# A change to a kernel

A Trainium2 kernel in raw Bass. Each change is traced through the code before it is run; then its result is given, and at the end why.

## The inputs

From the reference program:

~~~python
D_MODEL = 1024
BATCH = 1
SEQ = 512
DEPTH = 2
N_MIXERS = 2
N_POOL_LAYERS = (DEPTH + N_MIXERS - 1) // N_MIXERS
N_MLA_LAYERS = DEPTH // N_MIXERS
EXPAND = 2
POOL_WIDTH = EXPAND * D_MODEL
POOL_WINDOWS = (2, 4, 8, 16)
N_POOL_GROUPS = len(POOL_WINDOWS)
POOL_GROUP = POOL_WIDTH // N_POOL_GROUPS
N_HEADS = 16
QK_NOPE_DIM = 128
QK_ROPE_DIM = 64
QK_HEAD_DIM = QK_NOPE_DIM + QK_ROPE_DIM
V_HEAD_DIM = 128
Q_LORA_RANK = 384
KV_LORA_RANK = 256
MLA_WIDTH = N_HEADS * V_HEAD_DIM
MLA_IN_WIDTH = Q_LORA_RANK + KV_LORA_RANK + QK_ROPE_DIM + MLA_WIDTH
ROPE_THETA = 10000.0
Q_BLOCK = 128
EPS = 1e-6
DEPTH_2 = 1
CHUNK = 64
SGU_CHUNK = 128
HEAD_DIM = 64
D_ATTN = D_MODEL // 2
N_ATTN_HEADS = D_ATTN // HEAD_DIM
D_SGU = D_MODEL // 2
SGU_GROUP_DIM = 64
N_SGU_GROUPS = D_SGU // SGU_GROUP_DIM
D_MIX = D_ATTN + D_SGU
D_IN = 3 * D_ATTN + N_ATTN_HEADS + 2 * D_SGU
D_FF = -(-8 * D_MODEL // (3 * 256)) * 256
_drawn_inputs = setup_inputs
def setup_inputs(seed=0):
    out = dict(first_inputs(seed))
    for name, value in second_inputs(seed + 1).items():
        if name != "x":
            out[name + "_2"] = value
    return out
def setup_inputs(seed=0):
    import zlib
    import numpy as np
    out = dict(_drawn_inputs(seed))
    spreads = {}
    factors = {'pool_norm': 3.101,
     'pool_scale': 4.881,
     'mla_norm': 8.0,
     'mla_q_norm': 8.0,
     'mla_kv_norm': 8.0,
     'sgu_ln_g_2': 5.489,
     'sgu_ln_b_2': 32.084}
    for name, (base, spread) in spreads.items():
        noise = np.random.default_rng([zlib.crc32(name.encode()), seed]).standard_normal(out[name].shape)
        drawn = base * np.exp(spread * noise) if base else spread * noise
        out[name] = __import__('jax').numpy.asarray(drawn.astype(out[name].dtype))
    for name, factor in factors.items():
        out[name] = (out[name] * factor).astype(out[name].dtype)
    return out
~~~

## The kernel

This version passes the check below. Parts that the changes do not touch are left out, as marked.

~~~python
from contextlib import ExitStack
import numpy as np
import concourse.bass as bass
from concourse import mybir
P = 128
S = 512
NB = S // P
D = 1024
DC = D // P
POOL_W = 2048
WINDOWS = (2, 4, 8, 16)
PAD = max(WINDOWS)
PC = POOL_W // P
PG = PC // len(WINDOWS)
HEADS, NOPE, ROPE, VD = 16, 128, 64, 128
HALF = ROPE // 2
QC, KC = 384 // P, 256 // P
LC = QC + KC
MLA_SCALE = float(NOPE + ROPE) ** -0.5
GH = P // HALF
GROUPS = HEADS // GH
FOX_HEADS, FOX_D = 8, 64
FOX_PAIRS = FOX_HEADS // 2
D_ATTN = FOX_HEADS * FOX_D
SGU_G, SGU_D = 8, 64
D_SGU = SGU_G * SGU_D
AC = D_ATTN // P
SC = D_SGU // P
SGU_HALF = 64
FF = 2816
FC = FF // P
# ... lines 32 to 37 left out
TWO_PI = 6.283185307179586
TWO_PI_PARTS = (6.28125, 0.0019340515136718750, 1.2556659146e-06)
ROUNDER = 12582912.0
# ... lines 41 to 44 left out
N_COLUMNS = sum(n for _, n in COLUMN_SIZES)
TILE_SIZES = (("pool_u", PC), ("pool_z", PC), ("pool_group", PC * PG // 8), ("pool_out", PC), ("mla_in", LC + 2 + PC),
              ("heads", 5 * GROUPS), ("mla_out", PC), ("mix_qk", 9), ("mix_v", 4), ("mix_z", 8),
              ("mix_out", DC), ("ffn_up", 2 * FC), ("ffn_down", FC))
TILE = {name: sum(n for _, n in TILE_SIZES[:i]) for i, (name, _) in enumerate(TILE_SIZES)}
# ... lines 50 to 55 stand in the diff
UNITS = [(kind, g, j) for g in range(GROUPS) for tile in GROUP_TILES for kind, j in tile]
UNIT = {u: i for i, u in enumerate(UNITS)}
CHUNKS_OF = {"k": KC, "q": QC, "rope": QC}
def unit_place(kind, j):
    for i, tile in enumerate(GROUP_TILES):
        if (kind, j) in tile:
            before = tile[:tile.index((kind, j))]
            return i, 0 if kind == "v" else sum(CHUNKS_OF[k] for k, _ in before)
def sweep(engine, n, tail=0, first=0):
    turn_1, turns = max(1, -(-first // RING)), (n - tail) // RING
    done = min(turn_1 * RING, n)
    for unit in range(first, done):
        yield 0, unit
    if turns > turn_1 + 1:
        with engine.Fori(turn_1, turns) as turn:
            for j in range(RING):
                yield turn, j
        done = turns * RING
    for unit in range(done, n):
        yield 0, unit
def starts(turn, j, n):
    return isinstance(turn, int) and j < n
class NormSemaphores:
    def __init__(self, sem, stage, before, common):
        self.before = before
        self.mean, self.prepared, self.inv = common
        self.x_ready = sem(f"{stage}_x_ready") if stage != "pool" else None
        self.xg_hi = sem(f"{stage}_xg_hi") if stage != "final" else None
        self.xg_lo = sem(f"{stage}_xg_lo") if stage != "final" else None
# ... lines 85 to 94 left out
        self.weighted = sem(f"{kind}_weighted")
        self.out = sem(f"{kind}_out")
def build(nc, x_in, stream, columns, counts_in, positions, rows_in, w_s, spill, out):
# ... lines 98 to 102 left out
    with ctx:
        def sem(name):
            return ctx.enter_context(nc.semaphore(name))
        def sb(name, shape, dtype=f32):
            return ctx.enter_context(nc.sbuf_tensor(name, shape, dtype))
        def place(kib, name, shape, dtype=f32):
            with ExitStack() as s:
                if kib:
                    s.enter_context(nc.sbuf_tensor(f"below_{name}", [P, int(kib * 256)], f32))
                return s.enter_context(nc.sbuf_tensor(name, shape, dtype))
        def plain(ap):
            return ap.bitcast(f32)
        raw = sb("raw", [P, RAW, 1024])
        w_hi = sb("w_hi", [P, RING, 1024], f32r)
        w_lo = sb("w_lo", [P, RING, 1024], f32r)
# ... lines 118 to 126 left out
        inv = sb("inv", [P, S])
# ... lines 128 to 145 left out
        pooled_hi, pooled_lo = (place(80 + 32 * i, f"pooled_{i}", [P, PC, S], f32r) for i in range(2))
        pool_sq, pool_sqsum = place(144, "pool_sq", [P, 2, S]), place(148, "pool_sqsum", [P, S])
# ... lines 148 to 164 stand in the diff
        rope_q = place(108, "rope_q", [P, 2, GH, S], f32r)
# ... lines 166 to 175 left out
        ln_g, ln_b = place(72, "ln_g", [P, D_SGU]), place(74, "ln_b", [P, D_SGU])
# ... lines 177 to 194 left out
        ffn_sq, ffn_sqsum = place(136, "ffn_sq", [P, 2, S]), place(140, "ffn_sqsum", [P, S])
# ... lines 196 to 201 stand in the diff
            at = COLUMNS[name] + k
            return cols[:, at:at + 1]
        tile_loaded = [sem(f"tile_loaded_{i}") for i in range(RAW)]
        tile_hi, tile_lo, tile_used = sem("tile_hi"), sem("tile_lo"), sem("tile_used")
        cols_in, small_in, ln_in = sem("cols_in"), sem("small_in"), sem("ln_in")
# ... lines 207 to 209 left out
        norm = {n: NormSemaphores(sem, n, before, common)
# ... lines 211 to 215 left out
        z_silu = sem("z_silu")
# ... lines 217 to 224 stand in the diff
        lat_ready, lat_hi_done, lat_lo_done = sem("lat_ready"), sem("lat_hi_done"), sem("lat_lo_done")
        rope_k_ready, rope_k_hi_done, rope_k_lo_done = sem("rope_k_ready"), sem("rope_k_hi_done"), sem("rope_k_lo_done")
        mz_silu = sem("mz_silu")
        x_spilled, x_back = sem("x_spilled"), sem("x_back")
        unit_done, unit_hi, unit_evac = sem("unit_done"), sem("unit_hi"), sem("unit_evac")
        turned, turned_hi_done, turned_lo_done, rope_q_in = sem("turned"), sem("turned_hi_done"), sem("turned_lo_done"), sem("rope_q_in")
        mla, fox = HeadSemaphores(sem, "mla_head"), HeadSemaphores(sem, "fox_head")
# ... lines 232 to 244 left out
        branch_t, sgu_hi_done, sgu_lo_done = sem("branch_t"), sem("sgu_hi_done"), sem("sgu_lo_done")
# ... lines 246 to 251 stand in the diff
        def ends_tile(u):
            return GROUP_TILES[unit_place(u[0], u[2])[0]][-1] == (u[0], u[2])
        def wait_unit(engine, u):
            if ends_tile(u):
                engine.wait_ge(tile_used, unit_tile(u) + 1)
            else:
                engine.wait_ge(unit_done, sum(not ends_tile(o) for o in UNITS[:UNIT[u] + 1]))
# ... lines 259 to 292 left out
        def _(pool):
# ... lines 294 to 299 left out
            pool.affine_select(out=mask[:], in_=mask[:], compare_op=ALU.is_ge, fill=MASKED, base=0,
# ... lines 301 to 310 stand in the diff
            def settle(instruction):
                own[0] += 1
                instruction.then_inc(asteps, 1)
                act.wait_ge(asteps, own[0])
            def split_tile(stage, turn, j):
                t = TILE[stage] + j + AHEAD
                if isinstance(turn, int) and t >= N_TILES:
                    return
                act.wait_ge(tile_loaded[t % RAW], turn * (16 * RING // RAW) + 16 * (t // RAW + 1))
                if not starts(turn, t, RING):
                    act.wait_ge(tile_used, turn * RING + (t - RING + 1))
                act.activation(w_hi[:, t % RING, :], raw[:, t % RAW, :], ACT.Copy).then_inc(tile_hi, 1)
            def norm_in_chunk(n, k, xg, sq, sqsum, gain, loaded=None):
                if loaded:
                    act.wait_ge(loaded[k // 2], 16)
                else:
                    act.wait_ge(n.x_ready, k + 1)
                act.activation(xg[:, k, :], x[:, k, :], ACT.Copy, scale=gain(k)).then_inc(n.xg_hi, 1)
                if k >= 3:
                    act.wait_ge(n.summed, k - 2)
                act.activation(sq[:, k % 2, :] if k else sqsum[:], x[:, k, :], ACT.Square).then_inc(n.squared, 1)
            def norm_in(*norm_and_memory):
                for k in range(DC):
                    norm_in_chunk(norm_and_memory[0], k, *norm_and_memory[1:])
# ... lines 335 to 339 left out
            act.dma_start(b_f[:], rows_in[:, 0:FOX_HEADS]).then_inc(small_in, 16)
# ... lines 341 to 345 left out
            for n in range(PC):
                split_tile("pool_u", 0, n)
                if n == 0:
                    norm_root(norm["pool"])
                else:
                    act.wait_ge(pooled_ready, n)
# ... lines 352 to 390 stand in the diff
                if u == 0:
                    norm_root(norm["mla"])
                if 1 <= u <= LC:
                    act.wait_ge(mla_evac, u)
                    act.activation(lat_sq[:, u - 1, :], lat[:, u - 1, :], ACT.Square).then_inc(lat_squared, 1)
                if u == LC + 2:
                    for i in range(2):
                        act.wait_ge(lat_prepared, i + 1)
                        act.activation(lat_sqsum[:, i, :], lat_sqsum[:, i, :], ACT.Sqrt).then_inc(lat_inv, 1)
                    act.wait_ge(rope_k_ready, 1)
                    act.activation(rope_k_hi[:], rope_a[:], ACT.Copy).then_inc(rope_k_hi_done, 1)
# ... lines 402 to 443 left out
            def transposed_high(s, h, target):
                if h:
                    act.wait_ge(s.weighted, h)
                for b in range(NB):
                    act.wait_ge(s.transposed, NB * h + b + 1)
                    act.activation(target[:, COLUMN[b]:COLUMN[b + 1]], bank[3 + b % 2][:, 0:S - P * b],
                                   ACT.Copy).then_inc(s.prob_t_hi, 1)
# ... lines 451 to 455 left out
            for h in range(HEADS):
                g, j = h // GH + 1, h % GH
                transposed_high(mla, h, prob_t_hi)
                if h + 1 < HEADS:
                    exps(mla, h + 1, prob, MLA_SCALE)
                if g < GROUPS:
# ... lines 462 to 475 stand in the diff
                    act.wait_ge(n.summed, 2 * (k - 2))
# ... lines 477 to 482 stand in the diff
                split_tile("mix_qk", 0, u)
                if u == 0:
                    act.wait_ge(n.prepared, n.before + 1)
                    act.activation(inv_1[:], mean_sq[:], ACT.Sqrt).then_inc(n.inv, 1)
                    act.wait_ge(n.prepared, n.before + 2)
                    act.activation(inv[:], mean_sq[:], ACT.Sqrt).then_inc(n.inv, 1)
                elif u != 5:
# ... lines 490 to 492 left out
                    act.activation(target[:, (m - 1) % 4, :], qk_t[:, (m - 1) % 2, :], ACT.Copy).then_inc(qk_hi, 1)
# ... lines 494 to 579 left out
            def act_high(turn, n):
                index = turn * 2 + n
                act.wait_ge(act_ready, index + 1)
                act.activation(act_hi[:, index, :], up[:, n % 2, :], ACT.Copy).then_inc(act_hi_done, 1)
            for turn, j in sweep(act, 2 * FC):
                split_tile("ffn_up", turn, j)
                if starts(turn, j, 1):
                    norm_root(norm["ffn"])
                if j % 2 == 0:
                    act.wait_ge(ffn_evac, turn * RING + (j + 1))
                    act.activation(gated[:, j // 2 % 2, :], gated[:, j // 2 % 2, :], ACT.Silu).then_inc(gate_silu, 1)
# ... lines 591 to 608 stand in the diff
        def _(dve):
            own = [0]
            def settle(instruction):
                own[0] += 1
                instruction.then_inc(steps, 1)
                dve.wait_ge(steps, own[0])
            def norm_chunk(n, k, xg_hi, xg_lo, gain, pairs):
                dve.wait_ge(n.xg_hi, k + 1)
                dve.scalar_tensor_tensor(xg_lo[:, k, :], x[:, k, :], gain(k), plain(xg_hi[:, k, :]),
                                         ALU.mult, ALU.subtract).then_inc(n.xg_lo, 1)
                if k:
                    dve.wait_ge(n.squared, len(pairs) * (k + 1))
                    if k >= 2:
                        dve.wait_ge(n.summed, len(pairs) * (k - 1))
                    for total, square in pairs:
                        dve.tensor_tensor(total, total, square(k), ALU.add).then_inc(n.summed, 1)
            def norm_mean(n, b, source_scale=1.0 / D):
                dve.wait_ge(n.mean, n.before + 1)
# ... lines 627 to 637 stand in the diff
                    if k < DC:
# ... lines 639 to 668 stand in the diff
            dve.tensor_copy(mask_r[:], mask[:]).then_inc(made, 1)
            dve.wait_ge(cols_in, 16)
            n = norm["pool"]
            for k in range(DC):
                norm_chunk(n, k, pool_xg_hi, pool_xg_lo, lambda c: col("pool_norm", c),
# ... lines 674 to 685 left out
            for c in range(PC):
# ... lines 687 to 702 left out
                dve.scalar_tensor_tensor(dst[:, edge:], total[:, PAD + edge:], 1.0 / window, u[:, PAD + edge:],
                                         ALU.mult, ALU.subtract)
                settle(dve.tensor_tensor(other[:, 0:edge], total[:, PAD:PAD + edge], counts[:, 0:edge], ALU.mult))
                dve.tensor_tensor(dst[:, 0:edge], other[:, 0:edge], u[:, PAD:PAD + edge], ALU.subtract).then_inc(pooled_ready, 1)
            for c in range(PC):
                dve.wait_ge(tile_used, TILE["pool_z"] + c + 1)
# ... lines 709 to 714 stand in the diff
                else:
                    dve.wait_ge(half_tile, c // 2 + 1)
# ... lines 717 to 723 stand in the diff
            for u in range(LC + 2 + PC):
                dve.wait_ge(tile_used, TILE["mla_in"] + u + 1)
                source = bank[u % 4][:]
                if u < LC:
                    dve.tensor_tensor(lat[:, u, :], source, inv[:], ALU.mult).then_inc(mla_evac, 1)
                elif u == LC:
                    dve.wait_ge(table_done, 2)
                    dve.tensor_tensor(rope_a[:], source, cos[:], ALU.mult).then_inc(mla_evac, 1)
                elif u == LC + 1:
                    dve.scalar_tensor_tensor(rope_b[:], source, col("rope_sign"), sin[:], ALU.mult, ALU.mult).then_inc(mla_evac, 1)
                    dve.wait_ge(mla_evac, LC + 2)
# ... lines 735 to 824 left out
            for h in range(HEADS):
# ... lines 826 to 833 left out
                dve.wait_ge(mla.weighted, h + 1)
                dve.wait_ge(mz_silu, h + 1)
                dve.tensor_tensor(z[:, h, :], bank[5][:], z[:, h, :], ALU.mult).then_inc(mla.out, 1)
                if g < GROUPS:
# ... lines 838 to 844 stand in the diff
            for k in range(DC + 1):
                if k < DC:
                    take_bank("mla_out", n, k)
                if k:
                    norm_chunk(n, k - 1, mix_xg_hi, mix_xg_lo, lambda c: gain12[:, c:c + 1], pairs)
            dve.wait_ge(n.mean, n.before + 1)
            settle(dve.tensor_scalar(mean_sq[:], bank[6][:], 1.0 / D, EPS, ALU.mult, ALU.add))
            dve.reciprocal(mean_sq[:], mean_sq[:]).then_inc(n.prepared, 1)
            dve.wait_ge(n.inv, n.before + 1)
            dve.wait_ge(n.mean, n.before + 2)
# ... lines 855 to 861 left out
            def qk_low(u):
                hi, lo = (fq_hi, fq_lo) if u < 4 else (fk_hi, fk_lo)
# ... lines 864 to 1023 left out
            for k in range(DC):
                take_bank("ffn_down", n, k)
                if k:
                    dve.wait_ge(n.squared, k + 1)
                    if k >= 2:
                        dve.wait_ge(n.summed, k - 1)
# ... lines 1030 to 1036 stand in the diff
            def three(target, a_hi, a_lo, b_hi, b_lo, start, stop):
                pe.matmul(target, a_hi, b_hi, start=start, stop=False)
                pe.matmul(target, a_hi, b_lo, start=False, stop=False)
                return pe.matmul(target, a_lo, b_hi, start=False, stop=stop)
            def wblock(t, i, width=P):
                return w_hi[:, t % RING, width * i:width * (i + 1)], w_lo[:, t % RING, width * i:width * (i + 1)]
            def wait_tile(turn, t):
                pe.wait_ge(tile_lo, turn * RING + (t + 1))
            def projection(stage, turn, j, b, xg_hi, xg_lo, xg_lo_done=None):
                t = TILE[stage] + j
                wait_tile(turn, t)
                for k in range(DC):
                    if xg_lo_done is not None:
                        pe.wait_ge(xg_lo_done, k + 1)
                    last = three(b[:], *wblock(t, k), xg_hi[:, k, :], xg_lo[:, k, :], k == 0, k == DC - 1)
                last.then_inc(tile_used, 1)
# ... lines 1053 to 1072 stand in the diff
                if not starts(turn, j, 4):
                    pe.wait_ge(in_evac, turn * RING + (j - 3))
# ... lines 1075 to 1078 left out
            for turn, j in sweep(pe, PC):
                pe.wait_ge(in_evac, turn * RING + (PC + j - 3))
                projection("pool_z", turn, j, bank[j % 4], pool_xg_hi, pool_xg_lo)
            for i in range(PC * PG // 8):
# ... lines 1083 to 1086 left out
                for half in range(2):
# ... lines 1088 to 1090 left out
                    else:
                        pe.wait_ge(y_ready, c - 3)
                    for k in range(PG):
# ... lines 1094 to 1105 stand in the diff
                    mean(n.summed, DC - 1, mla_sqsum[:], bank[MEAN_BANK], n.mean)
                if u == LC + 2:
                    for i in range(2):
                        mean(lat_summed, i + 1, lat_sqsum[:, i, :], bank[6 + i], lat_mean)
            def unit(u):
# ... lines 1111 to 1117 left out
                if kind == "v":
                    for c in range(KC):
                        hi, lo = wblock(t, c, S)
                        a = slice(P * j, P * (j + 1))
                        last = three(b[:], lat_hi[:, QC + c, a], lat_lo[:, QC + c, a], hi, lo, c == 0, c == KC - 1)
                else:
                    first, chunks, base = QC if kind == "k" else 0, CHUNKS_OF[kind], unit_place(kind, j)[1]
# ... lines 1125 to 1156 left out
            def weigh_mla(h):
# ... lines 1158 to 1161 left out
                for b in range(NB):
# ... lines 1163 to 1165 left out
                    last = three(bank[5][:, P * b:S], v_hi[:, b, a], v_lo[:, b, a], prob_t_hi[:, r], prob_t_lo[:, r],
# ... lines 1167 to 1174 left out
            pe.wait_ge(mla_evac, LC + 2 + PC)
# ... lines 1176 to 1179 left out
            for h in range(HEADS):
                g, j = h // GH + 1, h % GH
                for blocks in ((0, 1), (2, 3)):
                    transposes(mla, h, prob, probs, NB * (h + 1), blocks)
                    if h + 1 < HEADS:
                        scores_mla(h + 1, blocks)
# ... lines 1186 to 1200 stand in the diff
                        mean(n.summed, 2 * (DC - 1), mix_sqsum[:, i, :], bank[6 + i], n.mean)
                if u == 3:
                    pe.wait_ge(inv_both, 1)
                    for b in range(NB):
                        last = pe.matmul(bank[5][:, b:b + 1], inv[0:1, P * b:P * (b + 1)], ones[0:1, 0:1], start=True, stop=True)
                    last.then_inc(inv_t_sum, 1)
                if u == 5:
                    pe.wait_ge(f_ready, 1)
                    pe.wait_ge(inv_t_ready, 1)
                    for b in range(NB):
                        last = pe.transpose(bank[5][:, 8 * b:8 * b + 8], f_t[0:FOX_HEADS, P * b:P * (b + 1)],
                                            ident[0:FOX_HEADS, 0:FOX_HEADS])
                    last.then_inc(f_summed, 1)
                if u == 8:
                    pe.wait_ge(log_f_ready, 1)
                    for t in range(NB):
                        for b in range(t + 1):
                            last = pe.matmul(bank[6][0:FOX_HEADS, P * t:P * (t + 1)], log_f[:, b, :],
# ... lines 1219 to 1303 left out
            for first in (0, 4):
# ... lines 1305 to 1315 left out
                if first == 0:
                    for c in range(SC):
# ... lines 1318 to 1321 left out
                        for b in range(NB):
                            last = pe.transpose(bank[6 + c % 2][:, P * b:P * (b + 1)], zu[:, b, P * c:P * (c + 1)], ident[:])
                        last.then_inc(branch_t, 1)
                    pe.wait_ge(attn_prepared, 1)
                for n in range(first, first + 4):
                    t = TILE["mix_out"] + n
                    for k in range(SC):
                        if n == 0:
                            pe.wait_ge(sgu_lo_done, k + 1)
                        last = three(bank[4 + n % 4][:], *wblock(t, AC + k), sgu_hi[:, k, :], sgu_lo[:, k, :], k == 0, k == SC - 1)
                    last.then_inc(tile_used, 1)
            n = norm["ffn"]
            for turn, j in sweep(pe, 2 * FC):
                if starts(turn, j, 4):
                    pe.wait_ge(n.x_ready, j + 5)
                else:
                    pe.wait_ge(ffn_evac, turn * RING + (j - 3))
# ... lines 1339 to 1347 stand in the diff
           sgu_ln_g_2, sgu_ln_b_2, w_s_2, b_s_2, out_norm_g_2, w_out_2, ffn_norm_g_2, w_gate_up_2, w_down_2,
# ... lines 1349 to 1358 left out
    final_norm, final_norm_2 = np.asarray(final_norm), np.asarray(final_norm_g_2)
    stream = np.zeros((N_TILES, P, 8 * P), np.float32)
    def put(tile, at, part):
        stream[tile, :, at:at + part.shape[1]] = part
    def rows(w, k):
        return w[P * k:P * (k + 1)]
    def outputs(tile, w, at=0):
        for k in range(w.shape[0] // P):
            put(tile, at + P * k, rows(w, k))
    for n in range(2 * PC):
        outputs(TILE["pool_u"] + n, pool_w_in[:, P * n:P * (n + 1)])
    for c in range(PC):
# ... lines 1371 to 1378 stand in the diff
    half_1 = mla_w_in[:, LC * P:LC * P + HALF]
    half_2 = mla_w_in[:, LC * P + HALF:LC * P + ROPE]
    outputs(t + LC, np.concatenate([half_1, half_2] * 2, axis=1))
    outputs(t + LC + 1, np.concatenate([half_2, half_1] * 2, axis=1))
# ... lines 1383 to 1418 left out
    inv_freq = (1.0 / (10000.0 ** (np.arange(0, ROPE, 2, dtype=np.float32) / np.float32(ROPE)))).astype(np.float32)
# ... lines 1420 to 1422 left out
        final_norm_2, b_s, np.tile(inv_freq, GH), sign)], axis=1)
# ... lines 1424 to 1437 left out
    spill = nc.dram_tensor("spill", (P, DC, S), mybir.dt.float32, kind="Internal").ap()
# ... lines 1439 to 1442 left out
~~~

## The check

Each version is built for the chip and then run in the instruction-level simulator with its race detector on. The run must end, and the outputs must be finite and agree with the reference within bounds. A version can fail by a data race, a semaphore race, a deadlock, NaN or inf, wrong values, a read of memory that it has not written, or a refusal by the build. The simulator fills memory that was never written with NaN and refuses most reads of bytes that still belong to an earlier tile.

## Change 1, to the kernel above

~~~diff
--- before.py
+++ after.py
@@ -50,6 +50,9 @@
 N_TILES = sum(n for _, n in TILE_SIZES)
 RING = 4
 RAW = 2
+POOL_OUT_CHUNKS = (0, 1)
+DVE_OUT_CHUNKS = tuple(range(2, DC))
+OUT_ORDER = (2, 3, 0, 4, 5, 1, 6, 7)
 AHEAD = RING - 1
 GROUP_TILES = ((("k", 0), ("rope", 0), ("rope", 1)), (("k", 1), ("q", 0), ("q", 1)), (("k", 2), ("q", 2)),
                (("k", 3), ("q", 3)), tuple(("v", b) for b in range(NB)))
@@ -148,17 +151,18 @@
         u_pad = place(144, "u_pad", [P, 2, PAD + S])
         sum_a, sum_b = place(148.25, "sum_a", [P, PAD + S]), place(150.5, "sum_b", [P, PAD + S])
         pooled = place(152.75, "pooled", [P, 2, S])
-        y_hi, y_lo = (place(80 + 8 * i, f"y_{i}", [P, RING, S], f32r) for i in range(2))
+        y_hi = place(48, "y_hi", [P, PC, S], f32r)
+        y_lo = place(16, "y_lo", [P, PC, S], f32r)
         lat_hi, lat_lo = (place(48 + 10 * i, f"lat_{i}", [P, LC, S], f32r) for i in range(2))
         rope_k_hi, rope_k_lo = (place(68 + 2 * i, f"rope_k_{i}", [P, S], f32r) for i in range(2))
-        cos, sin = place(72, "cos", [P, S]), place(74, "sin", [P, S])
+        cos, sin = place(154.5, "cos", [P, S]), place(156.5, "sin", [P, S])
         rope_a, rope_b = place(76, "rope_a", [P, S]), place(78, "rope_b", [P, S])
         lat = place(96, "lat", [P, LC, S])
         mla_xg_hi, mla_xg_lo = (place(106 + 16 * i, f"mla_xg_{i}", [P, DC, S], f32r) for i in range(2))
         mla_sq, mla_sqsum = place(138, "mla_sq", [P, 2, S]), place(142, "mla_sqsum", [P, S])
         pos_i, angle = place(144, "pos_i", [P, S], i32), place(146, "angle", [P, S])
         turns_of, reduced = place(148, "turns_of", [P, S]), place(150, "reduced", [P, S])
-        lat_sq, lat_sqsum = place(144, "lat_sq", [P, LC, S]), place(154, "lat_sqsum", [P, 2, S])
+        lat_sq, lat_sqsum = place(80, "lat_sq", [P, LC, S]), place(90, "lat_sqsum", [P, 2, S])
         v_hi, v_lo = (place(8 * i, f"v_{i}", [P, NB, S], f32r) for i in range(2))
         k_hi, k_lo = (place(76 + 8 * i, f"k_{i}", [P, GH, S], f32r) for i in range(2))
         q_hi, q_lo = (place(92 + 8 * i, f"q_{i}", [P, GH, S], f32r) for i in range(2))
@@ -196,6 +200,7 @@
         act_hi, act_lo = (place(16 + 44 * i, f"act_{i}", [P, FC, S], f32r) for i in range(2))
         gated, up = place(142, "gated", [P, 2, S]), place(146, "up", [P, 2, S])
         fin_sq, fin_sqsum = place(104, "fin_sq", [P, 2, S]), place(108, "fin_sqsum", [P, S])
+        x_gained = place(110, "x_gained", [P, DC, S])
         bank = [ctx.enter_context(nc.psum_tensor(f"bank{b}", [P, S], f32)) for b in range(8)]
         MEAN_BANK = 7
         def col(name, k=0):
@@ -217,8 +222,7 @@
         half_tile = sem("half_tile")
         y_ready = sem("y_ready")
         y_hi_done, y_lo_done = sem("y_hi_done"), sem("y_lo_done")
-        Y_BEFORE = {"pool_out": 0, "mla_out": PC}
-        bank_done = {n: sem(f"{n}_bank_done") for n in ("pool_out", "mla_out", "ffn_down")}
+        chunk_done = sem("chunk_done")
         pos_in, angle_ready, table_done = sem("pos_in"), sem("angle_ready"), sem("table_done")
         mla_evac, lat_squared, lat_summed = sem("mla_evac"), sem("lat_squared"), sem("lat_summed")
         lat_mean, lat_prepared, lat_inv = sem("lat_mean"), sem("lat_prepared"), sem("lat_inv")
@@ -246,6 +250,7 @@
         attn_hi_done, attn_lo_done = sem("attn_hi_done"), sem("attn_lo_done")
         attn_squared, attn_summed, attn_mean, attn_prepared, attn_inv_done = (sem(n) for n in ("attn_squared", "attn_summed", "attn_mean", "attn_prepared", "attn_inv_done"))
         ffn_evac, gate_silu, act_ready, act_hi_done, act_lo_done = (sem(n) for n in ("ffn_evac", "gate_silu", "act_ready", "act_hi_done", "act_lo_done"))
+        gained, pool_out_ready = sem("gained"), sem("pool_out_ready")
         out_ready, stored = sem("out_ready"), sem("stored")
         def unit_tile(u):
             return TILE["heads"] + 5 * u[1] + unit_place(u[0], u[2])[0]
@@ -301,10 +306,20 @@
                                pattern=[[-1, P]], channel_multiplier=1).then_inc(patterns, 1)
             pool.affine_select(out=upper[:], in_=upper[:], compare_op=ALU.is_ge, fill=0.0, base=0,
                                pattern=[[1, P]], channel_multiplier=-1).then_inc(patterns, 1)
-            for turn, j in sweep(pool, N_TILES):
-                pool.wait_ge(tile_hi, turn * RING + (j + 1))
-                pool.tensor_tensor(w_lo[:, j % RING, :], raw[:, j % RAW, :], plain(w_hi[:, j % RING, :]),
-                                   ALU.subtract).then_inc(tile_lo, 1)
+            def low_tiles(n, first=0):
+                for turn, j in sweep(pool, n, first=first):
+                    pool.wait_ge(tile_hi, turn * RING + (j + 1))
+                    pool.tensor_tensor(w_lo[:, j % RING, :], raw[:, j % RAW, :], plain(w_hi[:, j % RING, :]),
+                                       ALU.subtract).then_inc(tile_lo, 1)
+            low_tiles(TILE["mla_out"] + RING)
+            for k in range(PC):
+                pool.wait_ge(y_hi_done, PC + k + 1)
+                pool.tensor_tensor(y_lo[:, k, :], z[:, k, :], plain(y_hi[:, k, :]), ALU.subtract).then_inc(y_lo_done, 1)
+            low_tiles(N_TILES, first=TILE["mla_out"] + RING)
+            pool.wait_ge(norm["final"].inv, norm["final"].before + 1)
+            for k in POOL_OUT_CHUNKS:
+                pool.wait_ge(gained, k + 1)
+                pool.tensor_tensor(x_gained[:, k, :], x_gained[:, k, :], inv[:], ALU.mult).then_inc(pool_out_ready, 1)
         @block.scalar
         def _(act):
             own = [0]
@@ -352,39 +367,36 @@
                     act.activation(pooled_hi[:, n - 1, :], pooled[:, (n - 1) % 2, :], ACT.Copy).then_inc(pooled_hi_done, 1)
             for n in range(PC):
                 split_tile("pool_z", 0, n)
+                if n in (6, 9):
+                    i = (n - 6) // 3
+                    act.wait_ge(angle_ready, i + 1)
+                    act.activation((sin, cos)[i][:], reduced[:], ACT.Sin).then_inc(table_done, 1)
                 if n == 0:
                     act.wait_ge(pooled_ready, PC)
+                    act.dma_start(pos_i[:], positions).then_inc(pos_in, 16)
                     act.activation(pooled_hi[:, PC - 1, :], pooled[:, (PC - 1) % 2, :], ACT.Copy).then_inc(pooled_hi_done, 1)
                 else:
                     act.wait_ge(in_evac, PC + n)
                     act.activation(z[:, n - 1, :], z[:, n - 1, :], ACT.Silu).then_inc(z_silu, 1)
             act.wait_ge(in_evac, 2 * PC)
             act.activation(z[:, PC - 1, :], z[:, PC - 1, :], ACT.Silu).then_inc(z_silu, 1)
+            def y_high(k, before=0):
+                act.wait_ge(mla.out if before else y_ready, k + 1)
+                act.activation(y_hi[:, k, :], z[:, k, :], ACT.Copy).then_inc(y_hi_done, 1)
+            def out_stage(stage, norm_chunk, first=0):
+                for k in range(first, PC):
+                    split_tile(stage, 0, k)
+                    if k >= 3 and k % 2:
+                        norm_chunk((k - 3) // 2)
+                norm_chunk(DC - 1)
             for n in range(PC * PG // 8):
                 split_tile("pool_group", 0, n)
-            def out_split(stage, ready, before):
-                def chunk_hi(turn, k):
-                    act.wait_ge(ready, turn * RING + (k + 1))
-                    if not starts(turn, k, RING):
-                        act.wait_ge(tile_used, turn * RING + (TILE[stage] + k - RING + 1))
-                    index = turn * RING + k
-                    act.activation(y_hi[:, k % RING, :], z[:, index, :], ACT.Copy).then_inc(y_hi_done, 1)
-                before()
-                for k in range(AHEAD):
-                    chunk_hi(0, k)
-                for turn, j in sweep(act, PC, tail=AHEAD):
-                    split_tile(stage, turn, j)
-                    if not isinstance(turn, int) or j + AHEAD < PC:
-                        chunk_hi(turn, j + AHEAD)
-                    if stage == "pool_out" and isinstance(turn, int) and j == 3:
-                        for i, table in enumerate((sin, cos)):
-                            act.wait_ge(angle_ready, i + 1)
-                            act.activation(table[:], reduced[:], ACT.Sin).then_inc(table_done, 1)
-            def before_pool_out():
-                act.wait_ge(tile_used, TILE["pool_out"])
-                act.dma_start(pos_i[:], positions).then_inc(pos_in, 16)
-            out_split("pool_out", y_ready, before_pool_out)
-            norm_in(norm["mla"], mla_xg_hi, mla_sq, mla_sqsum, lambda k: col("mla_norm", k))
+                if n:
+                    y_high(2 * n - 2)
+                    y_high(2 * n - 1)
+            y_high(PC - 2)
+            y_high(PC - 1)
+            out_stage("pool_out", lambda k: norm_in_chunk(norm["mla"], k, mla_xg_hi, mla_sq, mla_sqsum, lambda c: col("mla_norm", c)))
             act.dma_start(spill, x[:]).then_inc(x_spilled, 16)
             for u in range(LC + 2 + PC):
                 split_tile("mla_in", 0, u)
@@ -462,14 +474,15 @@
                     if j == 1:
                         turn_split(g)
                     prepare(g, j)
-            def before_mla_out():
-                act.wait_ge(mla.weighted, HEADS)
-                act.dma_start(x[:], spill).then_inc(x_back, 16)
-            out_split("mla_out", mla.out, before_mla_out)
+                elif h == 12:
+                    split_tile("mla_out", 0, 0)
+                for k in {12: range(0, 4), 13: range(4, 8), 14: (8, 9), 15: range(10, 15)}.get(h, ()):
+                    y_high(k, PC)
+            act.wait_ge(mla.weighted, HEADS)
+            act.dma_start(x[:], spill).then_inc(x_back, 16)
+            y_high(PC - 1, PC)
             n = norm["mix"]
-            act.dma_start(ln_g[:], rows_in[:, FOX_HEADS:FOX_HEADS + D_SGU]).then_inc(ln_in, 16)
-            act.dma_start(ln_b[:], rows_in[:, FOX_HEADS + D_SGU:]).then_inc(ln_in, 16)
-            for k in range(DC):
+            def mix_norm_chunk(k):
                 act.wait_ge(n.x_ready, k + 1)
                 act.activation(mix_xg_hi[:, k, :], x[:, k, :], ACT.Copy, scale=gain12[:, k:k + 1]).then_inc(n.xg_hi, 1)
                 if k >= 3:
@@ -477,6 +490,9 @@
                 act.activation(mix_sq[:, k % 2, 0, :] if k else mix_sqsum[:, 0, :], x[:, k, :], ACT.Square).then_inc(n.squared, 1)
                 act.activation(mix_sq[:, k % 2, 1, :] if k else mix_sqsum[:, 1, :], x[:, k, :], ACT.Square,
                                scale=col("final_norm", k)).then_inc(n.squared, 1)
+            out_stage("mla_out", mix_norm_chunk, first=1)
+            act.dma_start(ln_g[:], rows_in[:, FOX_HEADS:FOX_HEADS + D_SGU]).then_inc(ln_in, 16)
+            act.dma_start(ln_b[:], rows_in[:, FOX_HEADS + D_SGU:]).then_inc(ln_in, 16)
             act.wait_ge(n.summed, 2 * (DC - 1))
             act.dma_start(ws_raw[:], w_s).then_inc(ws_in, 16)
             for u in range(9):
@@ -591,18 +607,30 @@
                 elif not starts(turn, j, 2):
                     act_high(turn, j // 2 - 1)
             act_high(0, FC - 1)
-            for k in range(FC):
-                split_tile("ffn_down", 0, k)
             n = norm["final"]
-            for k in range(DC):
+            def final_chunk(k):
                 act.wait_ge(n.x_ready, k + 1)
+                if k in POOL_OUT_CHUNKS:
+                    act.activation(x_gained[:, k, :], x[:, k, :], ACT.Copy, scale=col("final_norm_2", k)).then_inc(gained, 1)
                 if k >= 3:
                     act.wait_ge(n.summed, k - 2)
                 act.activation(fin_sq[:, k % 2, :] if k else fin_sqsum[:], x[:, k, :], ACT.Square).then_inc(n.squared, 1)
+            done = 0
+            for k in range(FC):
+                split_tile("ffn_down", 0, k)
+                if done < DC and FC * (done + 1) <= 8 * (k - 1):
+                    final_chunk(done)
+                    done += 1
+            for k in range(done, DC):
+                final_chunk(k)
             norm_root(n)
-            for k in range(DC):
-                act.wait_ge(out_ready, k + 1)
-                act.dma_start(out[:, k, :], x[:, k, :]).then_inc(stored, 16)
+            for k in OUT_ORDER:
+                if k in POOL_OUT_CHUNKS:
+                    act.wait_ge(pool_out_ready, POOL_OUT_CHUNKS.index(k) + 1)
+                    act.dma_start(out[:, k, :], x_gained[:, k, :]).then_inc(stored, 16)
+                else:
+                    act.wait_ge(out_ready, DVE_OUT_CHUNKS.index(k) + 1)
+                    act.dma_start(out[:, k, :], x[:, k, :]).then_inc(stored, 16)
             act.wait_ge(stored, 16 * DC)
             act.wait_ge(x_spilled, 16)
         @block.vector
@@ -627,11 +655,13 @@
                 settle(dve.tensor_scalar(mean_sq[:], b[:], source_scale, EPS, ALU.mult, ALU.add))
                 dve.reciprocal(mean_sq[:], mean_sq[:]).then_inc(n.prepared, 1)
             def take_bank(stage, n, k):
-                if k < DC - 1:
-                    dve.wait_ge(bank_done[stage], k + 1)
-                else:
-                    dve.wait_ge(tile_used, TILE[stage] + dict(TILE_SIZES)[stage])
-                dve.tensor_tensor(x[:, k, :], bank[k][:], x[:, k, :], ALU.add).then_inc(n.x_ready, 1)
+                if stage != "ffn_down":
+                    dve.wait_ge(tile_used, TILE[stage] + 2 * (k + 1))
+                elif FC * (k + 1) % 8 == 0:
+                    dve.wait_ge(tile_used, TILE[stage] + FC * (k + 1) // 8)
+                else:
+                    dve.wait_ge(chunk_done, sum(FC * (c + 1) % 8 != 0 for c in range(k + 1)))
+                dve.tensor_tensor(x[:, k, :], bank[(k + 4) % 8][:], x[:, k, :], ALU.add).then_inc(n.x_ready, 1)
             def residual(stage, name, xg_hi, xg_lo, sq, sqsum, gain):
                 n = norm[name]
                 for k in range(DC + 1):
@@ -639,30 +669,22 @@
                         take_bank(stage, n, k)
                     if k:
                         norm_chunk(n, k - 1, xg_hi, xg_lo, gain, [(sqsum[:], lambda c: sq[:, c % 2, :])])
-            def out_low(stage):
-                for turn, j in sweep(dve, PC):
-                    dve.wait_ge(y_hi_done, turn * RING + (Y_BEFORE[stage] + j + 1))
-                    index = turn * RING + j
-                    dve.tensor_tensor(y_lo[:, j % RING, :], z[:, index, :], plain(y_hi[:, j % RING, :]),
-                                      ALU.subtract).then_inc(y_lo_done, 1)
-                    if stage == "pool_out" and isinstance(turn, int) and j == 3:
-                        rope_angles()
-            def rope_angles():
-                dve.wait_ge(pos_in, 16)
-                settle(dve.tensor_copy(angle[:], pos_i[:]))
-                settle(dve.tensor_scalar(angle[:], angle[:], col("inv_freq"), None, ALU.mult))
-                for i, ahead in enumerate((0.0, 0.25)):
-                    settle(dve.tensor_scalar(turns_of[:], angle[:], 1.0 / TWO_PI, ahead, ALU.mult, ALU.add))
-                    settle(dve.tensor_scalar(turns_of[:], turns_of[:], ROUNDER, None, ALU.add))
-                    settle(dve.tensor_scalar(turns_of[:], turns_of[:], ROUNDER, None, ALU.subtract))
-                    if i:
-                        dve.wait_ge(table_done, 1)
-                    settle(dve.scalar_tensor_tensor(reduced[:], turns_of[:], -TWO_PI_PARTS[0], angle[:], ALU.mult, ALU.add))
-                    for part in TWO_PI_PARTS[1:]:
-                        settle(dve.scalar_tensor_tensor(reduced[:], turns_of[:], -part, reduced[:], ALU.mult, ALU.add))
-                    if i:
-                        settle(dve.tensor_scalar(reduced[:], reduced[:], TWO_PI / 4, None, ALU.add))
-                    dve.tensor_scalar(reduced[:], reduced[:], 3.1415925, -3.1415925, ALU.min, ALU.max).then_inc(angle_ready, 1)
+            def rope_angles(i):
+                if i == 0:
+                    dve.wait_ge(pos_in, 16)
+                    settle(dve.tensor_copy(angle[:], pos_i[:]))
+                    settle(dve.tensor_scalar(angle[:], angle[:], col("inv_freq"), None, ALU.mult))
+                settle(dve.tensor_scalar(turns_of[:], angle[:], 1.0 / TWO_PI, (0.0, 0.25)[i], ALU.mult, ALU.add))
+                settle(dve.tensor_scalar(turns_of[:], turns_of[:], ROUNDER, None, ALU.add))
+                settle(dve.tensor_scalar(turns_of[:], turns_of[:], ROUNDER, None, ALU.subtract))
+                if i:
+                    dve.wait_ge(table_done, 1)
+                settle(dve.scalar_tensor_tensor(reduced[:], turns_of[:], -TWO_PI_PARTS[0], angle[:], ALU.mult, ALU.add))
+                for part in TWO_PI_PARTS[1:]:
+                    settle(dve.scalar_tensor_tensor(reduced[:], turns_of[:], -part, reduced[:], ALU.mult, ALU.add))
+                if i:
+                    settle(dve.tensor_scalar(reduced[:], reduced[:], TWO_PI / 4, None, ALU.add))
+                dve.tensor_scalar(reduced[:], reduced[:], 3.1415925, -3.1415925, ALU.min, ALU.max).then_inc(angle_ready, 1)
             dve.memset(ones[:], 1.0).then_inc(made, 1)
             dve.wait_ge(patterns, 6)
             dve.tensor_copy(ident_r[:], ident[:]).then_inc(made, 1)
@@ -709,6 +731,11 @@
                 dve.tensor_tensor(z[:, c, :], bank[c % 4][:], inv[:], ALU.mult).then_inc(in_evac, 1)
                 if c < 2:
                     pooled_low(PC - 2 + c)
+                if c in (4, 7):
+                    rope_angles((c - 4) // 3)
+            def y_low(c):
+                dve.wait_ge(y_hi_done, c + 1)
+                dve.tensor_tensor(y_lo[:, c, :], z[:, c, :], plain(y_hi[:, c, :]), ALU.subtract).then_inc(y_lo_done, 1)
             for c in range(PC):
                 if c % 2:
                     dve.wait_ge(tile_used, TILE["pool_group"] + c // 2 + 1)
@@ -717,7 +744,9 @@
                 dve.wait_ge(z_silu, c + 1)
                 dve.scalar_tensor_tensor(z[:, c, :], bank[c % 4][:], col("pool_scale", c), z[:, c, :],
                                          ALU.mult, ALU.mult).then_inc(y_ready, 1)
-            out_low("pool_out")
+                if c:
+                    y_low(c - 1)
+            y_low(PC - 1)
             residual("pool_out", "mla", mla_xg_hi, mla_xg_lo, mla_sq, mla_sqsum, lambda k: col("mla_norm", k))
             norm_mean(norm["mla"], bank[MEAN_BANK])
             dve.wait_ge(norm["mla"].inv, norm["mla"].before + 1)
@@ -838,7 +867,6 @@
                     if j == 1:
                         turned_low(g)
                     prepare(g, j)
-            out_low("mla_out")
             n = norm["mix"]
             dve.wait_ge(x_back, 16)
             pairs = [(mix_sqsum[:, i, :], lambda c, i=i: mix_sq[:, c % 2, i, :]) for i in range(2)]
@@ -1030,7 +1058,7 @@
                     dve.tensor_tensor(fin_sqsum[:], fin_sqsum[:], fin_sq[:, k % 2, :], ALU.add).then_inc(n.summed, 1)
             norm_mean(n, bank[0])
             dve.wait_ge(n.inv, n.before + 1)
-            for k in range(DC):
+            for k in DVE_OUT_CHUNKS:
                 dve.scalar_tensor_tensor(x[:, k, :], x[:, k, :], col("final_norm_2", k), inv[:], ALU.mult, ALU.mult).then_inc(out_ready, 1)
         @block.tensor
         def _(pe):
@@ -1053,20 +1081,15 @@
             def mean(sem_in, value, total, b, sem_out):
                 pe.wait_ge(sem_in, value)
                 pe.matmul(b[:], ones[:], total, start=True, stop=True).then_inc(sem_out, 1)
-            def out_product(stage, chunks, chunk_lo, lo_sem, lo_value, tail=1, free=()):
-                for turn, j in sweep(pe, chunks, tail=tail):
+            def out_product(stage, before):
+                for turn, j in sweep(pe, PC, tail=PC):
                     t = TILE[stage] + j
                     wait_tile(turn, t)
-                    pe.wait_ge(lo_sem, lo_value(turn, j))
-                    hi, lo = chunk_lo(turn, j)
-                    first, final = starts(turn, j, 1), isinstance(turn, int) and j == chunks - 1
-                    for n in range(DC):
-                        if first:
-                            for s_, v_ in free[n]:
-                                pe.wait_ge(s_, v_)
-                        last = three(bank[n][:], *wblock(t, n), hi, lo, first, final)
-                        if final and n < DC - 1:
-                            last.then_inc(bank_done[stage], 1)
+                    for i in range(8):
+                        k = 8 * (j % 2) + i
+                        if j < 2:
+                            pe.wait_ge(y_lo_done, before + k + 1)
+                        last = three(bank[(j // 2 + 4) % 8][:], *wblock(t, i), y_hi[:, k, :], y_lo[:, k, :], k == 0, k == PC - 1)
                     last.then_inc(tile_used, 1)
             n = norm["pool"]
             for turn, j in sweep(pe, PC):
@@ -1094,12 +1117,12 @@
                         last = three(bank[c % 4][:], *wblock(t, PG * half + k), pooled_hi[:, PG * group + k, :],
                                      pooled_lo[:, PG * group + k, :], k == 0, k == PG - 1)
                     last.then_inc(tile_used if half else half_tile, 1)
-            out_product("pool_out", PC, lambda turn, j: (y_hi[:, j % RING, :], y_lo[:, j % RING, :]),
-                        y_lo_done, lambda turn, j: turn * RING + (j + 1),
-                        free=[[(y_ready, PC - 4 + b + 1)] if b < 4 else [] for b in range(8)])
+            out_product("pool_out", 0)
             n = norm["mla"]
             for u in range(LC + 2 + PC):
-                if u >= 4:
+                if u < 4:
+                    pe.wait_ge(n.x_ready, u + 5)
+                else:
                     pe.wait_ge(mla_evac, u - 3)
                 projection("mla_in", 0, u, bank[u % 4], mla_xg_hi, mla_xg_lo, n.xg_lo if u == 0 else None)
                 if u == 0:
@@ -1186,15 +1209,15 @@
                 weigh_mla(h)
                 if g < GROUPS:
                     prepare(g, j)
-            out_product("mla_out", PC, lambda turn, j: (y_hi[:, j % RING, :], y_lo[:, j % RING, :]),
-                        y_lo_done, lambda turn, j: turn * RING + (PC + j + 1),
-                        free=[[(mla.out, HEADS)]] + [[]] * 7)
+            out_product("mla_out", PC)
             n = norm["mix"]
             for u in range(9):
                 if u == 8:
                     pe.wait_ge(f_ready, 1)
                 elif u >= 4:
                     pe.wait_ge(qk_ready, u - 3)
+                else:
+                    pe.wait_ge(n.x_ready, u + 5)
                 projection("mix_qk", 0, u, bank[u % 4], mix_xg_hi, mix_xg_lo, n.xg_lo if u == 0 else None)
                 if u == 0:
                     for i in range(2):
@@ -1339,9 +1362,19 @@
                 projection("ffn_up", turn, j, bank[j % 4], ffn_xg_hi, ffn_xg_lo, n.xg_lo if starts(turn, j, 1) else None)
                 if starts(turn, j, 1):
                     mean(n.summed, DC - 1, ffn_sqsum[:], bank[MEAN_BANK], n.mean)
-            out_product("ffn_down", FC, lambda turn, j: (act_hi[:, turn * RING + j, :], act_lo[:, turn * RING + j, :]),
-                        act_lo_done, lambda turn, j: turn * RING + (j + 1),
-                        free=[[(ffn_evac, 2 * FC)]] + [[]] * 7)
+            for n in range(DC):
+                for k in range(FC):
+                    block_n = FC * n + k
+                    t = TILE["ffn_down"] + block_n // 8
+                    if block_n % 8 == 0:
+                        wait_tile(0, t)
+                    if n == 0:
+                        pe.wait_ge(act_lo_done, k + 1)
+                    last = three(bank[(n + 4) % 8][:], *wblock(t, block_n % 8), act_hi[:, k, :], act_lo[:, k, :], k == 0, k == FC - 1)
+                    if block_n % 8 == 7:
+                        last.then_inc(tile_used, 1)
+                    elif k == FC - 1:
+                        last.then_inc(chunk_done, 1)
             mean(norm["final"].summed, DC - 1, fin_sqsum[:], bank[0], norm["final"].mean)
 def kernel(x, positions, pool_norm, pool_w_in, pool_w_group, pool_scale, pool_w_out, mla_norm, mla_w_in,
            mla_q_norm, mla_w_q_b, mla_kv_norm, mla_w_kv_b, mla_w_out, final_norm, mix_norm_g_2, w_in_2, b_f_2,
@@ -1371,8 +1404,11 @@
         g, n = divmod(c, PG)
         outputs(TILE["pool_group"] + c // 2, pool_w_group[g][:, P * n:P * (n + 1)], PG * P * (c % 2))
     for name, w in (("pool_out", pool_w_out), ("mla_out", mla_w_out), ("ffn_down", w_down)):
-        for k in range(w.shape[0] // P):
-            put(TILE[name] + k, 0, rows(w, k))
+        chunks = w.shape[0] // P
+        for n in range(DC):
+            for k in range(chunks):
+                i = chunks * n + k
+                put(TILE[name] + i // 8, P * (i % 8), rows(w, k)[:, P * n:P * (n + 1)])
     t = TILE["mla_in"]
     for n in range(LC):
         outputs(t + n, mla_w_in[:, P * n:P * (n + 1)])
~~~

### Trace

1. The diff in order.
- Constants: POOL_OUT_CHUNKS (0,1), DVE_OUT_CHUNKS 2..7, OUT_ORDER.
- Places: y_hi 48–80, y_lo 16–48 (16 chunks each), cos/sin 154.5–158.5, lat_sq 80–90, lat_sqsum 90–94, x_gained 110–126.
- Semaphores: bank_done is replaced by chunk_done; gained and pool_out_ready are new.
- Pool: low_tiles in two parts, with MLA y_lo between them, then two final products.
- ACT: Sin tables move into pool_z, y_high into pool_group and heads 12–15; norm chunks join the output stages; ln DMAs move later; the final chunks and stores change.
- DVE: take_bank takes bank (k+4)%8; rope_angles runs at c=4 and 7; y_low is per chunk.
- PE: output-major out_product and ffn_down, with x_ready waits for banks 0–3.
- Host: `put` packs output-major blocks.

2. Weight packing. The host index is i = chunks*n + k, tile i//8, block i%8. With 16 chunks, tile j holds n = j//2 and k = 8*(j%2)+i, exactly PE's index. Tile 0 is n=0, k 0..7; tile 7 is n=3, k 8..15; tile 15 is n=7, k 8..15. For FFN, 8*22 = 176 blocks fill 22 tiles, matching `("ffn_down", FC)`. The slice `rows(w, k)[:, P*n:P*(n+1)]` is the stationary block. Values agree.

3. Does `sweep(pe, PC, tail=PC)` skip work? turn_1=1, turns=0, done=4: units 0..3, no loop, then 4..15, all with turn 0. All 16 tiles run.

4. FFN completion counts. Ends of n are at 22, 44, 66, 88, 110, 132, 154, 176 blocks. Those at 88 and 176 coincide with `block_n % 8 == 7` and raise tile_used to +11 and +22. The other six raise chunk_done. take_bank waits chunk_done 1, 2, 3, tile_used +11, chunk_done 4, 5, 6, tile_used +22. Each match is exact.

5. PSUM bank reuse. n=0..3 use banks 4..7, n=4..7 use 0..3. For pool_out, the first two tiles wait to y_lo_done 16, which follows every y_ready read of banks 0..3. For mla_out, bank 4 is the first target; head 15 was weighed first, behind its transposed probabilities. Bank 5 starts at tile 2; tile 1 has waited for y_lo_done 32, hence y_hi_done 32 and mla.out 16. mla_in and mix_qk start bank u<4 only after `x_ready, u + 5`, which is chunk u+4, the reader of that bank. FFN banks 0..3 follow act_lo_done 22 and its evacuations. Final mean reuses bank 0 after summed 7, issued by DVE after reading it. The Trainium skill asks for guarding by bank; these waits do it.

6. Can pool_group deadlock? DVE c issues y_ready c+1 before y_low(c-1). At c=1, y_low(0) needs y_hi_done 1. ACT at n=1 needs tile_used group+1, reached by PE c=1, then y_ready 1. At c=10, y_low(9) needs ACT n=5, whose split needs group+5, meaning PE c=9, needing y_ready 6. The last chunks are covered by y_high(14), y_high(15) and y_low(15). No cycle.

7. y memory in the pool branch. y_hi covers 48–80 and y_lo 16–48. The place of z and pool_xg is left out. Use of y_hi starts after all pool_z products. y_low touches z[k] and y_hi[k] only at index k, so an elementwise in-place overlay would be legal; whether z is at 16 is not printed.

8. Rope tables. positions is loaded to 144 after pooled_ready 16, so u_pad is finished. pooled is 152.75–156.75 and overlaps cos and the first quarter KiB of sin. ACT finished its pooled read at n=0; DVE finishes pooled_low(14), (15) at c=0, 1, ahead of angle_ready 1 at c=4. ACT writes sin at n=6. DVE c=7 waits table_done 1; ACT n=6 needs earlier in_evac, its split's tile waits (`tile_used` 22) and angle_ready 1. ACT n=9 needs angle_ready 2 from c=7. No cycle, and the writes are ordered.

9. Would later head buffers overwrite cos/sin at 154.5–158.5? The probability buffers' places are left out. The old lat_sqsum already reached 158, so the top grows by 0.5 KiB; the total cannot be formed.

10. lat_sq and lat_sqsum, 80–94, stay below lat at 96 and above rope_b's end at 80. Old pooled_hi is dead. k_hi/k_lo 76–92 and q_hi 92 follow the latent matmuls' inputs, after lat_sq is spent. mla_xg 106–138 and sums 138–144 are now written once pool_out tile 2 is done; they overlay pooled, whose PE reads ended in pool_group, not y.

11. MLA y_hi overlays lat (48–68), rope_k (68–72) and k_hi[0..1] (76–80). Before chunk 0, h=12 runs `split_tile("mla_out", 0, 0)`, which waits for every heads tile. Chunks 8, 9 end at 68. Chunks 10..14 come at h=15, after head 15's transposes, which PE issues after head 15's scores; the Trainium skill's TensorE page states that matmuls complete in program order. k_hi[0] and [1] serve heads 12, 13. Chunk 15 comes after weighted 16.

12. Pool order. TILE["mla_out"] = 16+16+8+16+23+20 = 99. The first call handles 0..102: Fori 1..24, then 100..102. ACT's h=12 split supplies tile 102. Pool then waits y_hi_done 17..32. The second call starts at 103, runs Fori 26..51, then 208, 209; N_TILES=210. ACT tile 103 needs PE tile 99, which needs y_lo_done 24, already on Pool's path. No cycle and no skipped tile. The operands are SBUF, legal for GpSimd.

13. Early mix norm. Previously x_ready 1 came in the last tile; now after tile 2, while PE reads y_hi/y_lo for 14 more. If mix_xg or mix_sq lay in 16–80, this would race. Their places are left out. The printed ln_g/ln_b at 72–76 do overlap y_hi, and their DMAs now follow `mix_norm_chunk(DC-1)`, hence tile_used +16. Nothing printed shows an overlap.

14. Final. ACT first does final_chunk(0) at k=4; its split needs four used tiles and x_ready 1 needs fewer than three. Chunks 0, 1 are scaled into x_gained, above act_lo's end at 104 and fin_sqsum's end at 110. Pool waits gained and inv before reading; stores wait pool_out_ready 1, 2 or out_ready 1..6. Eight stores give stored 128.

15. Printed counts and orders close. The riskiest access is the early mix_xg_hi write beside PE's y reads; the ln DMA placement shows that overlap ordered where addresses are printed, but mix_xg's address is not. Forecast: a pass, with a data race the main alternative.

Verdict before the run: it passes the check (chance of passing: 72 in 100).

### Result

The version passed the check.

## Why change 1 passed

A near version failed with a data race:

~~~text
RaceCondition: Single-core race (core 0)
WRITE(ln_g) without proper synchronization with prior op READ(y_hi) which is Pool instruction #127, but this WRITE is only synchronized with Pool instructions through #112. The current op is SDMA packets on HWDGE queue of Activation (qActDynamicHW) engines 0,1,2,3,4,5,6,7,8,9,10,11,12,13,14,15 (#6 on engine 0).
Prior Instruction I-345 :  PL TensorTensor wait:S[y_hi_done]>=29 out=[dt.float32r@y_lo_set+6144:[[8192, 128], [1, 512]]] in=[dt.float32@z_set+6144:[[8192, 128], [1, 512]], dt.float32@y_hi_set+6144:[[8192, 128], [1, 512]]] op=AluOpType.subtract  update:S[y_lo_done]++1
[cut]
~~~

From that version to this one:

~~~diff
--- before.py
+++ after.py
@@ -483,6 +483,4 @@
             y_high(PC - 1, PC)
             n = norm["mix"]
-            act.dma_start(ln_g[:], rows_in[:, FOX_HEADS:FOX_HEADS + D_SGU]).then_inc(ln_in, 16)
-            act.dma_start(ln_b[:], rows_in[:, FOX_HEADS + D_SGU:]).then_inc(ln_in, 16)
             def mix_norm_chunk(k):
                 act.wait_ge(n.x_ready, k + 1)
@@ -494,4 +492,6 @@
                                scale=col("final_norm", k)).then_inc(n.squared, 1)
             out_stage("mla_out", mix_norm_chunk, first=1)
+            act.dma_start(ln_g[:], rows_in[:, FOX_HEADS:FOX_HEADS + D_SGU]).then_inc(ln_in, 16)
+            act.dma_start(ln_b[:], rows_in[:, FOX_HEADS + D_SGU:]).then_inc(ln_in, 16)
             act.wait_ge(n.summed, 2 * (DC - 1))
             act.dma_start(ws_raw[:], w_s).then_inc(ws_in, 16)
~~~

The easiest place to break is the reuse of `y_hi`. It starts at 48 KiB and holds 16 chunks of 2 KiB, so chunk 12 lies at 72–74 and chunk 13 at 74–76. Those are the places of `ln_g` and `ln_b`.

In the near version the two DMAs stood right after `y_high(PC - 1, PC)`. That call waits for `mla.out` and writes a chunk. It says nothing about Pool having read `y_hi`. The message names this pair: a write of `ln_g` against Pool's subtract with `y_hi_done` >= 29 at offset 6144. That is 16 + 12 + 1 and 12 × 512, so chunk 12. The DMA was ordered only behind Pool instruction #112, and the read is #127. The PE reads of the same chunk were likely unordered too.

This version issues the DMAs after `out_stage("mla_out", mix_norm_chunk, first=1)`. Its last call waits for `n.x_ready` 8. DVE raises that after `tile_used` reaches `TILE["mla_out"]` + 16, which PE's last product raises. PE had waited for `y_lo_done` 32, so Pool's 16 subtracts were complete as well.

The rule behind the message: an overwrite needs a chain of waits from every earlier reader on another engine. The Trainium skill's statement that matmuls complete in program order lets that last product cover the earlier ones.

On a chip. No chip run of this version is shown, and a pass in the simulator leaves that open.

The trace in hindsight. The forecast was right. Step 13 decided it: it places the `ln_g` and `ln_b` DMAs on `y_hi` and ties them to `tile_used` +16. It names PE's reads there and leaves Pool's unmentioned; step 5's `y_lo_done` 32 supplies that half. 

Steps 7, 9 and 13 rested on left-out places: z and pool_xg, the probability buffers beside `cos` and `sin`, and mix_xg with mix_sq. The pass settles these for the simulator's run only. Step 11 follows `y_hi` over the latent and key buffers but does not test `y_lo` at 16–48 in the MLA stage. The pass covers that too, and no printed line shows what lay there before.

To carry over. When a staging buffer grows over the place of a later DMA's destination, check that the issuing engine has waited for the last reader on every engine, here Pool and PE, and not just for its own write of the buffer.
